# A change to a kernel

A Trainium2 kernel in Tile. Each change is traced through the code before it is run; then its result is given, and at the end why.

## The inputs

From the reference program:

~~~python
D_MODEL = 1024
BATCH = 1
SEQ = 2048
DEPTH = 1
GRID_W = 64
CTX_LEN = 256
MIX_DIM = D_MODEL
ATT_DIM = MIX_DIM // 2
CONV_DIM = MIX_DIM - ATT_DIM
HEAD_DIM = 64
N_HEADS = ATT_DIM // HEAD_DIM
NA_ROWS = 8
NA_COLS = 16
CONV_WIDTH = 31
D_FF = 4 * D_MODEL
IN_PROJ_DIM = 3 * ATT_DIM + 2 * CONV_DIM
N_MOD = 6
ROPE_BASE = 10000.0
EPS = 1e-6
kernel_name = 'hymba_na_conformer_dit_block'
_drawn_inputs = setup_inputs
def setup_inputs(seed: int = 0) -> dict:
    key = jax.random.key(seed)
    ks = jax.random.split(key, 18)
    n = jax.random.normal
    return {
        'x': n(ks[0], (BATCH, SEQ, D_MODEL), jnp.float32),
        'c': n(ks[1], (BATCH, D_MODEL), jnp.float32),
        'ctx': n(ks[2], (BATCH, CTX_LEN, D_MODEL), jnp.float32),
        'c_ctx': n(ks[3], (D_MODEL,), jnp.float32),
        'w_ada': n(ks[4], (DEPTH, D_MODEL, N_MOD * D_MODEL), jnp.float32) * (0.5 * D_MODEL ** -0.5),
        'b_ada': 0.02 * n(ks[5], (DEPTH, N_MOD * D_MODEL), jnp.float32),
        'norm1_g': 1.0 + 0.02 * n(ks[6], (DEPTH, D_MODEL), jnp.float32),
        'norm2_g': 1.0 + 0.02 * n(ks[7], (DEPTH, D_MODEL), jnp.float32),
        'w_in': n(ks[8], (DEPTH, D_MODEL, IN_PROJ_DIM), jnp.float32) * D_MODEL ** -0.5,
        'dw_kernel': n(ks[9], (DEPTH, CONV_WIDTH, CONV_DIM), jnp.float32) * CONV_WIDTH ** -0.5,
        'dw_bias': 0.02 * n(ks[10], (DEPTH, CONV_DIM), jnp.float32),
        'conv_ln_g': 1.0 + 0.02 * n(ks[11], (DEPTH, CONV_DIM), jnp.float32),
        'conv_ln_b': 0.02 * n(ks[12], (DEPTH, CONV_DIM), jnp.float32),
        'rpb': 0.5 * n(ks[13], (DEPTH, N_HEADS, 2 * NA_ROWS - 1, 2 * NA_COLS - 1), jnp.float32),
        'w_out': n(ks[14], (DEPTH, MIX_DIM, D_MODEL), jnp.float32) * MIX_DIM ** -0.5,
        'w_mlp1': n(ks[15], (DEPTH, D_MODEL, D_FF), jnp.float32) * D_MODEL ** -0.5,
        'w_mlp2': n(ks[16], (DEPTH, D_FF, D_MODEL), jnp.float32) * D_FF ** -0.5,
        'final_g': 1.0 + 0.02 * n(ks[17], (D_MODEL,), jnp.float32),
    }
def setup_inputs(seed=0):
    import zlib
    import numpy as np
    out = dict(_drawn_inputs(seed))
    spreads = {}
    factors = {'ctx': 3.104,
     'norm1_g': 8.0,
     'norm2_g': 15.718,
     'dw_bias': 24.769,
     'conv_ln_g': 36.202,
     'conv_ln_b': 39.105,
     'rpb': 7.564,
     'final_g': 22.438}
    for name, (base, spread) in spreads.items():
        noise = np.random.default_rng([zlib.crc32(name.encode()), seed]).standard_normal(out[name].shape)
        drawn = base * np.exp(spread * noise) if base else spread * noise
        out[name] = __import__('jax').numpy.asarray(drawn.astype(out[name].dtype))
    for name, factor in factors.items():
        out[name] = (out[name] * factor).astype(out[name].dtype)
    return out
~~~

## The kernel

This version passes the check below. Parts that the changes do not touch are left out, as marked.

~~~python
from collections import deque
from contextlib import ExitStack
import numpy as np
import concourse.bass as bass
import concourse.tile as tile
from concourse import mybir
from concourse.masks import make_identity
from concourse._compat import with_exitstack
F32 = mybir.dt.float32
F32R = mybir.dt.float32r
BF16 = mybir.dt.bfloat16
AF = mybir.ActivationFunctionType
ALU = mybir.AluOpType
PSUM = bass.MemoryType.PSUM
DRAM = bass.MemoryType.DRAM
P = 128
D = 1024
S = 2048
CTX = 256
ROWS, W = 32, 64
HD = 64
FF = 4096
CW = 31
PAD = CW // 2
NKR, NKC = 8, 16
NEG = -1e30
EPS = 1e-6
KD = D // P
BLK = 1024
NB = S // BLK
@with_exitstack
def hybrid_layer(ctx: ExitStack, tc: tile.TileContext, a: dict, out: bass.AP):
    nc = tc.nc
    TE, VE, SE, GE, SY = nc.tensor, nc.vector, nc.scalar, nc.gpsimd, nc.sync
    const = ctx.enter_context(tc.tile_pool(name="const", bufs=1))
    ring = ctx.enter_context(tc.tile_pool(name="ring", bufs=1))
    ps = ctx.enter_context(tc.tile_pool(name="ps", bufs=1, space=PSUM))
    dr = ctx.enter_context(tc.tile_pool(name="dr", bufs=1, space=DRAM))
    def psA(name):
        return ps.tile([P, 1024], F32, tag="A", bufs=4, name=name)
    def raw(name):
        return ring.tile([P, 1024], F32, tag="R", bufs=4, name=name)
    def wtile(name):
        return ring.tile([P, 1024], F32R, tag="W", bufs=8, name=name)
    def ttile(name):
        return ring.tile([P, 4096], F32R, tag="T", bufs=4, name=name)
    def gtile(shape, dt, name):
        return ring.tile(shape, dt, tag="G", bufs=4, name=name)
    def f(t):
        return t.bitcast(F32)
    def split_w(src_ap, kdim, name, pool_w=wtile):
        r = raw(name + "r")
        rv = r.rearrange("p (k n) -> p k n", k=kdim)
        for d, s in src_ap(rv):
            SY.dma_start(d, s)
        h, l = pool_w(name + "h"), pool_w(name + "l")
        SE.copy(h, r)
        GE.tensor_tensor(l, r, f(h), ALU.subtract)
        return h, l
    def mm3(outp, lh, ll, rh, rl, start, stop):
        TE.matmul(outp, lh, rh, start=start, stop=False)
        TE.matmul(outp, lh, rl, start=False, stop=False)
        TE.matmul(outp, ll, rh, start=False, stop=stop)
    q_d = dr.tile([4, 2, 2, P, S], F32, name="q_d")
    k_d = dr.tile([4, P, S + CTX], F32, name="k_d")
    v_d = dr.tile([S + CTX, 2 * 512], F32, name="v_d")
    at_d = dr.tile([4, P, S], F32, name="at_d")
    cv_d = dr.tile([4, P, S], F32, name="cv_d")
    xn_d = dr.tile([S, D], F32, name="xn_d")
    xm_d = dr.tile([S // 2, D], F32, name="xm_d")
    xc_d = dr.tile([CTX, D], F32, name="xc_d")
    g_d = dr.tile([4, D], F32, name="g_d")
    rp_d = dr.tile([120, 96], F32, name="rp_d")
    ZL = 120 * 96 + 96
    z_d = dr.tile([32 * ZL + 16384], F32, name="z_d")
    tf_d = dr.tile([8, 2, 32, 15 * 40], F32, name="tf_d")
    ti_d = dr.tile([8, 2, 32, 14 * 40], F32, name="ti_d")
    ident = const.tile([P, P], F32, name="ident")
    ones = const.tile([P, P], F32, name="ones")
    ones512 = const.tile([P, P], F32, name="ones512")
    epst = const.tile([P, 1], F32, name="epst")
    NV = 28
    vcol = const.tile([P, NV], F32, name="vcol")
    dwk = const.tile([P, 4, CW], F32, name="dwk")
    sil = const.tile([P, 16], F32, name="sil")
    rst = const.tile([P, 16], F32, name="rst")
    ip = ExitStack()
    pa = ip.enter_context(tc.tile_pool(name="pa", bufs=1))
    def rstd_of(dst, ss, n=D):
        SE.activation(dst, ss, AF.Sqrt, bias=epst, scale=1.0 / n)
        VE.reciprocal(dst, dst)
    vrow = gtile([P, P], F32, "vrow")
    VE.memset(vrow, 0.0)
    def kp(ap):
        return ap.rearrange("(k p) -> k p", p=P)
    rows = [(0, 8, kp(a["c"][0])), (8, 8, kp(a["c_ctx"])), (16, 4, kp(a["dw_bias"][0])),
# ... lines 97 to 114 left out
    silb = pa.tile([P, KD, P], F32, tag="m1", bufs=1, name="silb")
    VE.tensor_copy(silb.rearrange("p k (j n) -> p k j n", j=2),
                   sil.rearrange("p (j k) -> p k j", j=2).unsqueeze(3).broadcast_to([P, KD, 2, 64]))
    silh = pa.tile([P, KD, P], F32R, tag="cos", name="silh")
    sill = pa.tile([P, KD, P], F32R, tag="sin", name="sill")
# ... lines 120 to 122 left out
    def x_tile(name):
        return pa.tile([P, D], F32, tag="x", bufs=4, name=name)
# ... lines 125 to 127 left out
    gb = pa.tile([P, D], F32, tag="H", bufs=4, name="gb")
    dwr = gtile([CW, 512], F32, "dwr")
    SE.dma_start(dwr, a["dw_kernel"][0])
    for hf in (1, 0):
# ... lines 132 to 134 left out
    for kp_ in range(KD // 2):
        wt = ring.tile([P, 2, 2048], F32, tag="T", bufs=4, name=f"wa{kp_}")
# ... lines 137 to 161 left out
    def norm_mod(tiles, A, B, name, sq=None):
        n = len(tiles)
        ss = pa.tile([P, 4], F32, tag="ss", bufs=2, name=name + "ss")
        for i, xt in enumerate(tiles):
            jk = gtile([P, D], BF16, f"{name}j{i}")
            SE.activation(jk, xt, AF.Square, accum_out=ss[:, i:i + 1])
        rstd_of(ss[:, 0:n], ss[:, 0:n])
        def mod(i, eng=GE):
            xt = tiles[i]
            VE.scalar_tensor_tensor(xt, xt, ss[:, i:i + 1], A, ALU.mult, ALU.mult)
            eng.tensor_tensor(xt, xt, B, ALU.add)
        return mod
    def trans(xt, dh, dl, name):
        pt = psA(name)
        for k in range(KD):
            TE.transpose(pt[:, k * P:(k + 1) * P], xt[:, k * P:(k + 1) * P], ident)
        ptv = pt.rearrange("p (k n) -> p k n", k=KD)
        SE.copy(dh, ptv)
        VE.tensor_tensor(dl, ptv, f(dh), ALU.subtract)
    def new_T(name):
        th, tl = ttile(name + "h"), ttile(name + "l")
        return tuple(t.rearrange("p (k n) -> p k n", k=KD) for t in (th, tl))
    Ar = pa.tile([P, D], F32, name="Ar")
    Br = pa.tile([P, D], F32, name="Br")
# ... lines 186 to 196 left out
    Ac = pa.tile([P, D], F32, tag="acc", bufs=2, name="Ac")
    Bc = pa.tile([P, D], F32, tag="acc", bufs=2, name="Bc")
# ... lines 199 to 201 left out
    def bias_tables():
        rp = pa.tile([120, 96], F32, name="rp")
# ... lines 204 to 206 left out
        cm = pa.tile([64, 40], F32, name="cm")
        SY.dma_start(cm, a["colmask"])
        neg = pa.tile([64, 120], F32, name="neg")
# ... lines 210 to 213 left out
        for q in range(8):
            tb = pa.tile([64, 15, 40], F32, tag="cp", bufs=1, name=f"tb{q}")
# ... lines 216 to 225 left out
        for hf in range(2):
# ... lines 227 to 232 left out
        for hf in range(2):
            def src(rv, hf=hf):
                o = 0
                res = []
                for c0, n in segs:
                    res.append((rv[:, :, o:o + n],
                                w_in[hf * 512:(hf + 1) * 512, c0:c0 + n].rearrange("(k p) n -> p k n", p=P)))
                    o += n
                return res
            ws.append(split_w(src, 4, f"{name}_{hf}"))
        def get(k, sl):
            h, l = ws[k // 4]
            kk = k % 4
            return (h.rearrange("p (k n) -> p k n", k=4)[:, kk, sl],
                    l.rearrange("p (k n) -> p k n", k=4)[:, kk, sl])
        return get
    bg, bgp, pe_todo, pe_later = deque(), deque(), [], []
    def pump(nv, npool):
        for q, n in ((bg, nv), (bgp, npool)):
            for _ in range(n):
                if q:
                    q.popleft()()
    halo = pa.tile([P, 4, 2 * PAD], F32, name="halo")
    def conv(b, ct, Ht):
# ... lines 257 to 260 left out
        def first():
            acc = pa.tile([P, 1040], F32, tag="acc", bufs=2, name=f"acc{b}_{ct}")[:, 0:n]
            box["a"] = acc
            if on_pool:
                SE.activation(acc, Ht[:, 0:n], AF.Identity, bias=dwb[:, ct:ct + 1], scale=dwk[:, ct, 0:1])
            else:
                VE.tensor_scalar(acc, Ht[:, 0:n], dwk[:, ct, 0:1], dwb[:, ct:ct + 1], ALU.mult, ALU.add)
        def tap(j):
            acc = box["a"]
            if on_pool:
                pr = pa.tile([P, 1040], F32, tag="cp", bufs=1, name=f"cp{b}_{j}")[:, 0:n]
                SE.activation(pr, Ht[:, j:j + n], AF.Copy, scale=dwk[:, ct, j:j + 1])
                GE.tensor_tensor(acc, acc, pr, ALU.add)
            else:
                VE.scalar_tensor_tensor(acc, Ht[:, j:j + n], dwk[:, ct, j:j + 1], acc, ALU.mult, ALU.add)
            if j == CW - 1:
                SY.dma_start(cv_d[ct][:, t0:t0 + n], acc)
# ... lines 278 to 281 left out
    def ada_chunk(ch):
        box = {}
        def load(k):
            r = raw(f"wr{ch}_{k}")
            SY.dma_start(r, wada[k * P:(k + 1) * P, ch * D:(ch + 1) * D])
            box[k] = r
        def step(k):
            if k == 0:
                box["a"] = pa.tile([P, D], F32, tag="ada", bufs=1, name=f"ada{ch}")
# ... lines 291 to 302 left out
        def finish():
# ... lines 304 to 308 left out
            br = pa.tile([1, D], F32, tag="m1", bufs=1, name=f"br{ch}")
# ... lines 310 to 318 left out
    TH = [T0, None]
    def load_x_half(b, hf):
        tiles = []
        for i in range(4):
            if b == 0 and i < 3:
                xt = pa.tile([P, D], F32, tag="H", bufs=4, name=f"x{b}{hf}{i}")
            elif b == 0:
                xt = pa.tile([P, D], F32, tag="ada", bufs=1, name=f"x{b}{hf}{i}")
# ... lines 327 to 335 left out
    def trans_half(tiles, b, hf):
        T = new_T(f"t{b}{hf}")
        for i, xt in enumerate(tiles):
            sl = slice(i * P, (i + 1) * P)
            trans(xt, T[0][:, :, sl], T[1][:, :, sl], f"tr{b}{hf}{i}")
        TH[hf] = T
# ... lines 342 to 354 left out
    def ctxT(k, sl):
        return cth[k // 4][:, k % 4, sl], cth[2 + k // 4][:, k % 4, sl]
    def rope_store(b, sec, gq, hf, pt):
        nm = f"{b}{sec}{gq}{hf}"
# ... lines 359 to 362 left out
        qs = pa.tile([P, 2, 512], F32, tag="qs", bufs=1, name="qs" + nm)
        sw = gtile([P, 2, 512], F32, "sw" + nm)
        m1 = pa.tile([P, 2, 512], F32, tag="m1", bufs=1, name="m1" + nm)
        SE.activation(qs, ps2, AF.Copy, scale=(HD ** -0.5 if sec == "q" else 1.0))
# ... lines 367 to 377 left out
        for u, src in ((0, qs), (1, m1)):
# ... lines 379 to 385 left out
            for j in range(2):
                for hd in range(2):
                    for z, t in ((0, h), (1, l)):
                        SY.dma_start(
                            q_d[gq * 2 + j, hd, u][z * 64:z * 64 + 64, :].rearrange("p (h n) -> p h n", h=2)[
                                :, :, r0 * 32:r0 * 32 + 256],
                            f(t)[hd * 64:hd * 64 + 64, j])
    def v_tiles(gets, rows_, wget, gv, nm):
        pt = psA("pv" + nm)
        for i, get in enumerate(gets):
# ... lines 396 to 406 left out
    wnext = load_win(groups[0][3], "w0")
    adas = {ch: ada_chunk(ch) for ch in (2, 3, 4, 5)}
    RATE = {"u": (8, 3), "q": (6, 0), "k": (6, 1), "v": (7, 3)}
    NG = len(groups)
    for gi, (b, kind, idx, _) in enumerate(groups):
# ... lines 412 to 416 left out
        if kind == "u" and idx == 0:
            cosT = pa.tile([P, BLK], F32, tag="cos", name=f"cos{b}")
            sinT = pa.tile([P, BLK], F32, tag="sin", name=f"sin{b}")
# ... lines 420 to 422 left out
        if b == NB - 1 and kind == "q":
            xd = pa.tile([P, D], F32, tag="ada", bufs=1, name=f"xd{idx}")
            SY.dma_start(xd, xc_d[idx * P:(idx + 1) * P, :])
        if b == NB - 1 and kind == "v":
            v_tiles([lambda k, t=t: ctxT(k, slice(t * P, (t + 1) * P)) for t in range(2)], [S, S + P],
                    wget, idx, f"c{idx}")
        for hf in range(2):
            thv, tlv = TH[hf] if TH[hf] else (None, None)
            if kind == "u":
                ct = idx
                if hf == 0:
                    Ht = pa.tile([P, 1072], F32, tag="H", bufs=4, name=f"H{b}{ct}")
                    Hts[ct] = Ht
                    if b == 0:
                        GE.memset(Ht[:, 0:PAD], 0.0)
                    else:
                        VE.tensor_copy(Ht[:, 0:2 * PAD], halo[:, ct, :])
                        GE.memset(Ht[:, 2 * PAD + BLK:3 * PAD + BLK], 0.0)
                Ht = Hts[ct]
                o0 = PAD if b == 0 else 2 * PAD
                pt = psA(f"pu{b}{ct}{hf}")
                nq = 2 if gi == 0 and hf == 0 else 1
                for q_ in range(nq):
                    w_ = 512 // nq
                    for jj in (1, 0):
                        for k in range(KD):
                            lh, ll = wget(k, slice(jj * P, (jj + 1) * P))
                            mm3(pt[:, jj * 512 + q_ * w_:jj * 512 + (q_ + 1) * w_], lh, ll,
                                thv[:, k, q_ * w_:(q_ + 1) * w_], tlv[:, k, q_ * w_:(q_ + 1) * w_],
                                k == 0, k == KD - 1)
                sg = gtile([P, 512], F32, f"sg{b}{ct}{hf}")
                SE.activation(sg, pt[:, 512:1024], AF.Sigmoid)
                VE.tensor_tensor(Ht[:, o0 + hf * 512:o0 + (hf + 1) * 512], pt[:, 0:512], sg, ALU.mult)
                if hf == 1:
                    if b == 0:
                        VE.tensor_copy(halo[:, ct, :], Ht[:, PAD + BLK - 2 * PAD:PAD + BLK])
                    conv(b, ct, Ht)
            elif kind in "qk":
                pt = psA(f"p{kind}{b}{idx}{hf}")
                for j in range(2):
# ... lines 463 to 465 left out
                rope_store(b, kind, idx, hf, pt)
            else:
                for t2 in range(2):
                    def getter(tt, thv=thv, tlv=tlv):
                        sl = slice(tt * P, (tt + 1) * P)
                        return lambda k: (thv[:, k, sl], tlv[:, k, sl])
                    row = b * BLK + hf * 512 + t2 * 256
                    v_tiles([getter(2 * t2), getter(2 * t2 + 1)], [row, row + P], wget, idx, f"{b}{idx}{hf}{t2}")
            if gi == 0 and hf == 0:
                trans_half(xt1, 0, 1)
            if kind == "v" and idx == 1 and b + 1 < NB:
                if hf == 0:
                    trans_half(pend.pop("x"), b + 1, 0)
                    pend["x"] = load_x_half(b + 1, 1)
                else:
                    TH[1] = None
            if b > 0 and kind == "u" and idx == 0 and hf == 0:
                trans_half(pend.pop("x"), b, 1)
            if gi == 0 and hf == 1:
                ts_ = []
                for i in range(2):
# ... lines 487 to 490 left out
                for i in range(2):
                    mod(i)
                    SY.dma_start(xc_d[i * P:(i + 1) * P, :], ts_[i])
            if gi == 3 and hf == 0:
                bias_tables()
            todo, pe_todo[:] = list(pe_later), list(pe_todo)
            pe_later[:], pe_todo[:] = list(pe_todo), []
            for fn in todo:
                fn()
            if kind == "v" and idx == 1 and b + 1 < NB:
                pump(0, 0)
            else:
                pump(*RATE[kind])
        if kind == "v" and idx == 0 and b + 1 < NB:
            pend["x"] = load_x_half(b + 1, 0)
        if b == 0 and gi in (1, 3, 5, 7):
            bg.extend(adas[{1: 2, 3: 3, 5: 4, 7: 5}[gi]])
        if b == NB - 1 and kind == "u" and idx == 3:
            cth = [pa.tile([P, 4, 256], F32R, tag="x", bufs=4, name=f"ct{i}") for i in range(4)]
        if b == NB - 1 and kind == "q":
            i = idx
            xt = xd
            pt = psA(f"ctp{i}")
            for k in range(KD):
                TE.transpose(pt[:, k * P:(k + 1) * P], xt[:, k * P:(k + 1) * P], ident)
            for kq in range(2):
                pv_ = pt[:, kq * 512:(kq + 1) * 512].rearrange("p (k n) -> p k n", k=4)
                dh, dl = cth[kq][:, :, i * P:(i + 1) * P], cth[2 + kq][:, :, i * P:(i + 1) * P]
                SE.copy(dh, pv_)
                VE.tensor_tensor(dl, pv_, f(dh), ALU.subtract)
        if b == NB - 1 and kind == "k":
            pt = psA(f"pck{idx}")
            for j in range(2):
                for k in range(KD):
                    lh, ll = wget(k, slice(j * P, (j + 1) * P))
                    ch_, cl_ = ctxT(k, slice(0, 256))
                    mm3(pt[:, j * 512:j * 512 + 256], lh, ll, ch_, cl_, k == 0, k == KD - 1)
            kk_ = gtile([P, 2, 256], F32, f"kc{idx}")
            SE.copy(kk_, pt.rearrange("p (j n) -> p j n", j=2)[:, :, 0:256])
            for j in range(2):
                SY.dma_start(k_d[idx * 2 + j][:, S:S + CTX], kk_[:, j, :])
# ... lines 532 to 540 left out
    wo = {}
    def load_wo(i):
        n, kh = i // 2, i % 2
        def src(rv):
            return [(rv, w_out[kh * 512:(kh + 1) * 512, n * 256:(n + 1) * 256].rearrange("(k p) n -> p k n", p=P))]
        if i < 4:
            wo[i] = split_w(src, 4, f"wo{i}")
        else:
            if i % 2 == 0:
                wo["T", i // 2] = ttile(f"woT{i}")
            t = wo["T", i // 2]
            o = (i % 2) * 2048
            views = [t[:, o:o + 1024], t[:, o + 1024:o + 2048]]
            wo[i] = split_w(src, 4, f"wo{i}", lambda nm: views.pop(0))
    class Mix:
        def __init__(self, u, tiles, pool):
            self.u, self.tiles, self.pool = u, tiles, pool
        def load(self):
            u, pool = self.u, self.pool
            sl = slice(u * 256, (u + 1) * 256)
            self.ar, self.cx, self.sq = raw(f"ar{u}"), raw(f"cx{u}"), raw(f"sq{u}")
            SY.dma_start(self.cx.rearrange("p (k n) -> p k n", k=4), cv_d[:, :, sl].rearrange("k p n -> p k n"))
            SY.dma_start(self.ar.rearrange("p (k n) -> p k n", k=4), at_d[:, :, sl].rearrange("k p n -> p k n"))
            self.sums(self.cx)
        def sums(self, src):
            u, pool = self.u, self.pool
            s2 = pool.tile([P, 512], F32, tag="ms2", bufs=1, name=f"ms2{u}")
            self.s1 = pool.tile([P, 256], F32, tag="ms1", bufs=1, name=f"ms1{u}")
            GE.tensor_tensor(s2, src[:, 0:512], src[:, 512:1024], ALU.add)
            GE.tensor_tensor(self.s1, s2[:, 0:256], s2[:, 256:512], ALU.add)
        def p1(self):
            self.pt = psA(f"mx{self.u}")
            TE.matmul(self.pt[:, 0:256], ones512, self.s1, start=True, stop=True)
            c3 = self.cx.rearrange("p (k n) -> p k n", k=4)
            VE.tensor_tensor(c3, c3, self.pt[:, 0:256].unsqueeze(1).broadcast_to([P, 4, 256]), ALU.subtract)
            SE.activation(self.sq, self.cx, AF.Square)
            self.sums(self.sq)
        def p2(self):
            u, pool = self.u, self.pool
            for t in range(2):
                TE.matmul(self.pt[:, 256 + t:257 + t], self.s1[:, t * P:(t + 1) * P], ones512[:, 0:1],
                          start=True, stop=True)
            rs = pool.tile([P, 2], F32, tag="mrs", bufs=1, name=f"mrs{u}")
            rstd_of(rs, self.pt[:, 256:258], 1)
            self.dg = pool.tile([P, 2, P], F32, tag="mdg", bufs=1, name=f"mdg{u}")
            for t in range(2):
                VE.tensor_scalar(self.dg[:, t, :], ident, rs[:, t:t + 1], None, ALU.mult)
        def p3(self):
            u = self.u
            for t in range(2):
                TE.matmul(self.pt[:, 512 + t * P:512 + (t + 1) * P], ones, self.dg[:, t, :], start=True, stop=True)
            c3 = self.cx.rearrange("p (k n) -> p k n", k=4)
            VE.tensor_tensor(c3, c3, self.pt[:, 512:768].unsqueeze(1).broadcast_to([P, 4, 256]), ALU.mult)
            ah, al, ch, cl = (self.tiles(f"mt{u}{i}") for i in range(4))
            SE.copy(ah, self.ar)
            GE.tensor_tensor(al, self.ar, f(ah), ALU.subtract)
            for k in range(4):
                SE.activation(self.sq[:, k * 256:(k + 1) * 256], self.cx[:, k * 256:(k + 1) * 256],
                              AF.Silu, bias=lnb[:, k:k + 1], scale=lng[:, k:k + 1])
            VE.tensor_copy(ch, self.sq)
            VE.tensor_tensor(cl, self.sq, f(ch), ALU.subtract)
            self.hl = [(ah, al), (ch, cl)]
        def get(self, k, t):
            h, l = self.hl[k // 4]
            o = (k % 4) * 256 + t * P
            return h[:, o:o + P], l[:, o:o + P]
    SC0 = 440
    at = ExitStack()
    ap = at.enter_context(tc.tile_pool(name="ap", bufs=1))
    KT, KC, VC, QT, VT, BT = {}, {}, {}, {}, {}, {}
    def geom(g):
        if g == 0:
            return 0, 8
        if g == 7:
            return 24, 8
        return 4 * g - 4, 11
    def typ(g):
        return 0 if g == 0 else (2 if g == 7 else 1)
    def load_kc(pr):
        vc = ap.tile([P, 2, 2, P], F32R, tag="vc", bufs=2, name=f"vc{pr}")
        SY.dma_start(f(vc), v_d[S:S + CTX, pr * 256:(pr + 1) * 256].rearrange("(c p) (h s) -> p c h s", p=P, h=2))
        VC[pr] = vc
        for hd in range(2):
            r = ap.tile([P, 256], F32, tag="kcr", bufs=1, name=f"kcr{pr}{hd}")
            for dup in range(2):
                SY.dma_start(r[dup * 64:dup * 64 + 64, :], k_d[pr][hd * 64:hd * 64 + 64, S:S + CTX])
            kc = ap.tile([P, 2, 256], F32R, tag="kc", bufs=3, name=f"kc{pr}{hd}")
            VE.tensor_copy(kc[:, 0, :], r)
            GE.tensor_tensor(kc[:, 1, :], r, f(kc)[:, 0, :], ALU.subtract)
            KC[pr, hd] = kc
    def load_k(pr, hd, hf):
        if hf == 0:
            KT[pr, hd] = ttile(f"kt{pr}{hd}")
        kt = KT[pr, hd]
        r = raw(f"kr{pr}{hd}{hf}")
        for dup in range(2):
            SY.dma_start(r[dup * 64:dup * 64 + 64, :],
                         k_d[pr][hd * 64:hd * 64 + 64, hf * 1024:(hf + 1) * 1024])
        hh = kt[:, hf * 1024:(hf + 1) * 1024]
        VE.tensor_copy(hh, r)
        GE.tensor_tensor(kt[:, 2048 + hf * 1024:2048 + (hf + 1) * 1024], r, f(hh), ALU.subtract)
    def load_q(pr, hf, g):
        q = ap.tile([P, 2, 2, P], F32R, tag="q", bufs=3, name=f"q{pr}{hf}{g}")
        t0 = hf * 1024 + g * 128
        SY.dma_start(f(q), q_d[pr, :, :, :, t0:t0 + 128].rearrange("h u p n -> p h u n"))
        QT[pr, hf, g] = q
    def load_v(pr, hf, g):
        r0, nr = geom(g)
        v = ap.tile([P, 4, 2, P], F32R, tag="v", bufs=4, name=f"v{pr}{hf}{g}")
        vv = v_d[0:S, :].rearrange("(r c) n -> r c n", c=W)
        for ch in range((nr + 2) // 3):
            n = min(3, nr - 3 * ch)
            SY.dma_start(f(v)[0:n * 40, ch, :, :],
                         vv[r0 + 3 * ch:r0 + 3 * ch + n, hf * 24:hf * 24 + 40, pr * 256:(pr + 1) * 256])
        VT[pr, hf, g] = v
    def load_b(pr, hf, g, hd):
        ty = typ(g)
        key = (pr, hf, ty, hd)
        if key in BT:
            return
        h = pr * 2 + hd
        bt = ring.tile([P, 1024], F32, tag="W", bufs=8, name=f"bi{pr}{hf}{ty}{hd}")
        GE.memset(bt[:, SC0:696], 0.0)
        _, nr = geom(g)
        nw = nr * 40
        for i in range(4):
            src = (ti_d if ty == 1 else tf_d)[h, hf]
            o = (7 - i if ty == 0 else 3 - i) * 40
            SY.dma_start(bt[i * 32:(i + 1) * 32, SC0 - nw:SC0], src[:, o:o + nw])
        BT[key] = bt
    st_ = {}
    TW = psA("tw")
    TX = psA("tx")
    groups_ = [(pr, hf, g) for pr in range(4) for g in range(8) for hf in range(2)]
    NP = len(groups_)
    def qk(p, hd):
        pr, hf, g = groups_[p]
        r0, nr = geom(g)
        nw = nr * 40
        q, kt, kc = QT[pr, hf, g], KT[pr, hd], KC[pr, hd]
        s = psA(f"s{p}_{hd}")
        for z in range(2):
            win = kt[:, z * 2048:(z + 1) * 2048].rearrange("p (r c) -> p r c", c=W)[
                :, r0:r0 + nr, hf * 24:hf * 24 + 40]
            TE.matmul(s[:, 512 - nw:512], q[:, hd, 1, :], win, start=(z == 0), stop=(z == 1))
        for z in range(2):
            TE.matmul(s[:, 512:768], q[:, hd, 0, :], kc[:, z, :], start=(z == 0), stop=(z == 1))
        c0, nch = SC0 - nw, (nr + 2) // 3
        st_[p, hd] = d = {"c0": c0, "nch": nch, "nr": nr}
        bt = BT[pr, hf, typ(g), hd]
        sb = ap.tile([P, 696], F32, tag="S", bufs=7, name=f"sb{p}_{hd}")
        mx = ap.tile([P, 1], F32, tag="mx", bufs=4, name=f"mx{p}_{hd}")
        VE.tensor_tensor_reduce(sb[:, c0:696], s[:, 512 - nw:768], bt[:, c0:696], 1.0, -3e38,
                                ALU.add, ALU.max, mx)
        nm = ap.tile([P, 1], F32, tag="nm", bufs=4, name=f"nm{p}_{hd}")
        VE.tensor_scalar(nm, mx, -1.0, None, ALU.mult)
        sm = ap.tile([P, 1], F32, tag="sm", bufs=4, name=f"sm{p}_{hd}")
        pb = sb
        SE.activation(pb[:, c0:696], sb[:, c0:696], AF.Exp, bias=nm, accum_out=sm)
        d["pb"], d["sm"] = pb, sm
    def norm(p, hd):
        d = st_[p, hd]
        c0, pb = d["c0"], d["pb"]
        ri = ap.tile([P, 1], F32, tag="ri", bufs=4, name=f"ri{p}_{hd}")
        VE.reciprocal(ri, d["sm"])
        GE.tensor_scalar(pb[:, c0:696], pb[:, c0:696], ri, 1.0, ALU.mult, ALU.mult)
    def tr_win(p, hd):
        d = st_[p, hd]
        c0, nch, pb = d["c0"], d["nch"], d["pb"]
        t = TW[:, hd * 512:(hd + 1) * 512]
        for ch in range(nch):
            TE.transpose(t[0:120, ch * P:(ch + 1) * P], pb[:, c0 + 120 * ch:c0 + 120 * ch + 120], ident)
        pw = gtile([P, 4, 2, P], F32R, f"pw{p}_{hd}")
        tv = t[0:120, 0:nch * P].rearrange("p (c n) -> p c n", c=nch)
        SE.copy(pw[0:120, 0:nch, 0, :], tv)
        VE.tensor_tensor(pw[0:120, 0:nch, 1, :], tv, f(pw)[0:120, 0:nch, 0, :], ALU.subtract)
        d["pw"] = pw
    def tr_ctx(p):
        t = TX[:, 0:512]
        for hd in range(2):
            pb = st_[p, hd]["pb"]
            for ch in range(2):
                o = (2 * hd + ch) * P
                TE.transpose(t[:, o:o + P], pb[:, SC0 + P * ch:SC0 + P * ch + P], ident)
        pc = ap.tile([P, 4, 2, P], F32R, tag="pc", bufs=2, name=f"pc{p}")
        tv = t.rearrange("p (c n) -> p c n", c=4)
        SE.copy(pc[:, :, 0, :], tv)
        VE.tensor_tensor(pc[:, :, 1, :], tv, f(pc)[:, :, 0, :], ALU.subtract)
        st_[p, "pc"] = pc
    def pvm(p, hd):
        pr, hf, g = groups_[p]
        d = st_.pop((p, hd))
        nch, nr, pw, pc = d["nch"], d["nr"], d["pw"], st_[p, "pc"]
        v, vc = VT[pr, hf, g], VC[pr]
        o = TX[:, 512 + hd * 256:768 + hd * 256]
        for ch in range(nch):
            n = 40 * min(3, nr - 3 * ch)
            TE.matmul(o, v[0:n, ch, hd, :], pw[0:n, ch, :, :], start=(ch == 0), stop=False)
        for ch in range(2):
            TE.matmul(o, vc[:, ch, hd, :], pc[:, 2 * hd + ch, :, :], start=False, stop=(ch == 1))
    def fold(p):
        pr, hf, g = groups_[p]
        st_.pop((p, "pc"))
        ob = ap.tile([P, 2, 256], F32, tag="ob", bufs=1, name=f"ob{p}")
        SE.copy(ob, TX[:, 512:1024].rearrange("p (j n) -> p j n", j=2))
        t1 = ap.tile([P, 2, P], F32, tag="t1", bufs=1, name=f"t1{p}")
        t2 = ap.tile([64, 2, P], F32, tag="t2", bufs=1, name=f"t2{p}")
        if hf == 0:
            st_["ao"] = ap.tile([64, 2, 4, W], F32, tag="ao", bufs=2, name=f"ao{p}")
        ao = st_["ao"]
        GE.tensor_tensor(t1, ob[:, :, 0:P], ob[:, :, P:2 * P], ALU.add)
        GE.tensor_scalar(t2, t1[64:128], 1.0, 1.0, ALU.mult, ALU.mult)
        for h in range(2):
            GE.tensor_tensor(ao[:, h, :, hf * 32:hf * 32 + 32], t1[0:64, h].rearrange("p (r c) -> p r c", c=32),
                             t2[:, h].rearrange("p (r c) -> p r c", c=32), ALU.add)
        if hf == 1:
            st_["store"] = (at_d[pr].rearrange("(h d) n -> d h n", h=2)[:, :, g * 256:(g + 1) * 256],
                            ao.rearrange("p h r c -> p h (r c)"))
    def loads(p):
        if p + 3 < NP:
            for hd in range(2):
                load_b(*groups_[p + 3], hd)
        if p + 2 < NP:
            load_q(*groups_[p + 2])
        if p + 1 < NP:
            load_v(*groups_[p + 1])
        pr, within = p // 16, p % 16
        if pr < 3 and 8 <= within < 12:
            load_k(pr + 1, within % 2, (within - 8) // 2)
        if pr < 3 and within == 13:
            load_kc(pr + 1)
        if pr == 3 and within in (2, 4, 6, 8):
            load_wo(within // 2 + 3)
    load_kc(0)
    for hf in range(2):
        for hd in range(2):
            load_k(0, hd, hf)
    for p in range(2):
        load_q(*groups_[p])
        for hd in range(2):
            load_b(*groups_[p], hd)
    load_b(*groups_[2], 0)
    load_b(*groups_[2], 1)
    load_v(*groups_[0])
    mix0 = Mix(0, lambda nm: gtile([P, 1024], F32R, nm), ap)
    for p in range(NP + 2):
        if "store" in st_:
            SY.dma_start(*st_.pop("store"))
        if p < NP:
            loads(p)
            qk(p, 0)
        if p == NP - 1:
            mix0.load()
        if 0 <= p - 1 < NP:
            norm(p - 1, 1)
            tr_win(p - 1, 0)
        if 0 <= p - 2 < NP:
            pvm(p - 2, 0)
        if p == NP:
            load_wo(0)
            load_wo(1)
            mix0.p1()
        if p < NP:
            qk(p, 1)
            norm(p, 0)
        if 0 <= p - 1 < NP:
            tr_win(p - 1, 1)
            tr_ctx(p - 1)
        if p == NP + 1:
            mix0.p2()
        if 0 <= p - 2 < NP:
            pvm(p - 2, 1)
            fold(p - 2)
    mix0.p3()
    if "store" in st_:
        SY.dma_start(*st_.pop("store"))
    load_wo(2)
    load_wo(3)
    at.close()
    T2 = {}
    with tc.tile_pool(name="po", bufs=1) as po:
        rows_ = []
        for i, nm in ((0, "g1"), (2, "A2"), (3, "B2")):
            r = po.tile([P, D], F32, name=nm)
            SY.dma_start(r, g_d[i].partition_broadcast(P))
            rows_.append(r)
        g1, A2, B2 = rows_
        def later(t, xw):
            if t < 4:
                if t == 0:
                    T2[0, 0] = new_T("h20")
                sl = slice(t * P, (t + 1) * P)
                trans(xw, T2[0, 0][0][:, :, sl], T2[0, 0][1][:, :, sl], f"th{t}")
            elif t >= 8:
                SY.dma_start(xm_d[(t - 8) * P:(t - 7) * P, :], xw)
        prev = None
        keep = []
        mix = mix0
        for t in range(16):
            u, th_ = t // 2, t % 2
            if th_ == 0 and u < 7:
                if u % 2 == 0:
                    nmix = Mix(u + 1, lambda nm: po.tile([P, 1024], F32R, tag="mt", bufs=4, name=nm), po)
                else:
                    nmix = Mix(u + 1, lambda nm: gtile([P, 1024], F32R, nm), po)
                nmix.load()
            xt = po.tile([P, D], F32, tag="xo", bufs=2, name=f"xo{t}")
            SY.dma_start(xt, xin[t * P:(t + 1) * P, :])
            pp = psA(f"po{t}")
            for n in range(4):
                for k in range(KD):
# ... lines 852 to 854 left out
                    mm3(pp[:, n * 256:(n + 1) * 256], lh, ll,
                        wh[:, kk * 256:(kk + 1) * 256], wl[:, kk * 256:(kk + 1) * 256], k == 0, k == KD - 1)
                if u < 7 and th_ == 0 and n in (1, 2, 3):
                    (None, nmix.p1, None, nmix.p2)[n] and (None, nmix.p1, None, nmix.p2)[n]()
                if u < 7 and th_ == 1 and n == 1:
                    nmix.p3()
            if th_ == 1:
                mix = nmix
            if prev is not None:
                later(t - 1, prev)
            tm = po.tile([P, D], F32, tag="tm", bufs=1, name=f"tm{t}")
            VE.tensor_tensor(tm, pp, g1, ALU.mult)
            GE.tensor_tensor(xt, tm, xt, ALU.add)
            SY.dma_start(xn_d[t * P:(t + 1) * P, :], xt)
            if 4 <= t < 8:
                xw = po.tile([P, D], F32, tag="xk", bufs=4, name=f"xk{t}")
                keep.append(xw)
            else:
                xw = po.tile([P, D], F32, tag="xw", bufs=2, name=f"xw{t}")
            SE.activation(xw, xt, AF.Square, accum_out=rst[:, t:t + 1])
            rstd_of(rst[:, t:t + 1], rst[:, t:t + 1])
            VE.scalar_tensor_tensor(xw, xt, rst[:, t:t + 1], A2, ALU.mult, ALU.mult)
            GE.tensor_tensor(xw, xw, B2, ALU.add)
            prev = xw
        later(15, prev)
# ... lines 880 to 883 left out
    with tc.tile_pool(name="mp", bufs=1) as mp:
        g2 = mp.tile([P, D], F32, name="g2")
        SY.dma_start(g2, g_d[1].partition_broadcast(P))
        fg = mp.tile([P, D], F32, name="fg")
        SY.dma_start(fg, a["final_g"].partition_broadcast(P))
        NC = FF // 256
        def load_w1(c):
            ws = []
            for kh in range(2):
                def src(rv, kh=kh):
                    return [(rv, w1[kh * 512:(kh + 1) * 512, c * 256:(c + 1) * 256].rearrange(
                        "(k p) n -> p k n", p=P))]
                ws.append(split_w(src, 4, f"w1_{c}{kh}"))
            return ws
        def load_w2(c):
            ws = []
            for kh in range(2):
                def src(rv, kh=kh):
                    return [(rv[:, 0, :], w2[c * 256 + kh * P:c * 256 + (kh + 1) * P, :])]
                ws.append(split_w(src, 1, f"w2_{c}{kh}"))
            return ws
        def trans_next(b, hf):
            T2[b, hf] = new_T(f"h2{b}{hf}")
            for i in range(4):
                t = hf * 4 + i
                xt = mp.tile([P, D], F32, tag="xm", bufs=4, name=f"xm{t}")
                SY.dma_start(xt, xm_d[t * P:(t + 1) * P, :])
                sl = slice(i * P, (i + 1) * P)
                trans(xt, T2[b, hf][0][:, :, sl], T2[b, hf][1][:, :, sl], f"tm{t}")
        def hidden(b, c, hf, w1s):
            thv, tlv = T2[b, hf]
            pp = psA(f"ph{b}{c}{hf}")
            hh, hl = gtile([P, 2, 512], F32R, f"hh{b}{c}{hf}"), gtile([P, 2, 512], F32R, f"hl{b}{c}{hf}")
            for fc in range(2):
                pf = pp[:, fc * 512:(fc + 1) * 512]
                for k in range(KD):
                    wh, wl = w1s[k // 4]
                    o = (k % 4) * 256 + fc * P
                    mm3(pf, wh[:, o:o + P], wl[:, o:o + P], thv[:, k, :], tlv[:, k, :], k == 0, k == KD - 1)
                nm = f"{b}{c}{hf}{fc}"
                rl = mp.tile([P, 512], F32, tag="rl", bufs=2, name="rl" + nm)
                SE.activation(rl, pf, AF.Relu)
                sq = mp.tile([P, 512], F32, tag="sq", bufs=2, name="sq" + nm)
                VE.scalar_tensor_tensor(sq, pf, 0.0, rl, ALU.max, ALU.mult)
                SE.copy(hh[:, fc, :], sq)
                VE.tensor_tensor(hl[:, fc, :], sq, f(hh)[:, fc, :], ALU.subtract)
            return hh, hl
        w1n = load_w1(0)
        for b in range(NB):
            accs, xfs = [], []
            for c in range(NC):
# ... lines 935 to 940 left out
                for tt in range(8):
# ... lines 942 to 950 left out
                    if c == 0:
                        accs.append(mp.tile([P, D], F32, tag="ac", bufs=8, name=f"ac{b}{tt}"))
                        VE.tensor_copy(accs[tt], po_)
                    elif not last:
                        VE.tensor_tensor(accs[tt], po_, accs[tt], ALU.add)
                    ac = accs[tt]
                    if c == NC - 2:
                        xt = mp.tile([P, D], F32, tag="xm", bufs=4, name=f"xf{t}")
                        SY.dma_start(xt, xn_d[t * P:(t + 1) * P, :])
                        VE.tensor_tensor(ac, ac, g2, ALU.mult)
                        GE.tensor_tensor(ac, xt, ac, ALU.add)
                    if last:
                        y = mp.tile([P, D], F32, tag="y", bufs=2, name=f"y{t}")
                        VE.tensor_tensor(y, po_, g2, ALU.mult)
                        GE.tensor_tensor(ac, y, ac, ALU.add)
                        ss = mp.tile([P, 1], F32, tag="ssf", bufs=2, name=f"ssf{t}")
                        SE.activation(y, ac, AF.Square, accum_out=ss)
                        rstd_of(ss, ss)
                        VE.scalar_tensor_tensor(ac, ac, ss, fg, ALU.mult, ALU.mult)
                        SY.dma_start(out[t * P:(t + 1) * P, :], ac)
                    if last and b + 1 < NB and tt == 1:
                        trans_next(b + 1, 0)
                    if last and b + 1 < NB and tt == 5:
                        trans_next(b + 1, 1)
_INS = ['x', 'c', 'ctx', 'c_ctx', 'w_ada', 'b_ada', 'norm1_g', 'norm2_g', 'w_in', 'dw_kernel', 'dw_bias',
        'conv_ln_g', 'conv_ln_b', 'rpb', 'w_out', 'w_mlp1', 'w_mlp2', 'final_g']
def _shape_constants():
# ... lines 978 to 981 left out
    for p in range(P):
        d = p % HD
        ang = ((row if d < 32 else col) * inv[d % 16]).astype(np.float32)
        cos[p] = np.cos(ang)
        sin[p] = np.sin(ang) * (-1.0 if d % 32 < 16 else 1.0)
    cm = np.full((64, 40), NEG, np.float32)
    for c in range(64):
# ... lines 989 to 992 left out
def kernel(**inputs):
# ... lines 994 to 996 left out
    from concourse.bass_utils import run_bass_kernel_spmd as _run
    nc = _bacc.Bacc("TRN2", target_bir_lowering=False, num_devices=1)
    arrays, args = {}, {}
    named = {n: np.ascontiguousarray(inputs[n]) for n in _INS}
    named.update(_shape_constants())
    for name, arr in named.items():
        arrays[f"in_{name}"] = arr
        args[name] = nc.dram_tensor(f"in_{name}", arr.shape, _mybir.dt.from_np(arr.dtype), kind="ExternalInput").ap()
    out = nc.dram_tensor("out_0", (1, S, D), F32, kind="ExternalOutput").ap()
    with _tile.TileContext(nc, schedule_with_timeline_sim=True) as tc:
        hybrid_layer(tc, args, out[0])
    r = _run(nc, [arrays], core_ids=[0])
    return r.results[0]["out_0"]
~~~

## The check

Each version is built for the chip and then run in the instruction-level simulator with its race detector on. The run must end, and the outputs must be finite and agree with the reference within bounds. A version can fail by a data race, a semaphore race, a deadlock, NaN or inf, wrong values, a read of memory that it has not written, or a refusal by the build. The simulator fills memory that was never written with NaN and refuses most reads of bytes that still belong to an earlier tile. Tile gives a tile its slot at its first write; tiles of one tag take their slots in the order in which the code first writes them, while other ready work may be reordered; a deadlock over slots is found when the kernel is built.

## Change 1, to the kernel above

~~~diff
--- before.py
+++ after.py
@@ -685,48 +685,60 @@
             TE.matmul(s[:, 512 - nw:512], q[:, hd, 1, :], win, start=(z == 0), stop=(z == 1))
         for z in range(2):
             TE.matmul(s[:, 512:768], q[:, hd, 0, :], kc[:, z, :], start=(z == 0), stop=(z == 1))
-        c0, nch = SC0 - nw, (nr + 2) // 3
-        st_[p, hd] = d = {"c0": c0, "nch": nch, "nr": nr}
+        st_[p, hd] = {"s": s, "c0": SC0 - nw, "nw": nw, "nch": (nr + 2) // 3, "nr": nr}
+    def addmax(p, hd):
+        pr, hf, g = groups_[p]
+        d = st_[p, hd]
+        c0, nw = d["c0"], d["nw"]
         bt = BT[pr, hf, typ(g), hd]
         sb = ap.tile([P, 696], F32, tag="S", bufs=7, name=f"sb{p}_{hd}")
         mx = ap.tile([P, 1], F32, tag="mx", bufs=4, name=f"mx{p}_{hd}")
-        VE.tensor_tensor_reduce(sb[:, c0:696], s[:, 512 - nw:768], bt[:, c0:696], 1.0, -3e38,
+        VE.tensor_tensor_reduce(sb[:, c0:696], d["s"][:, 512 - nw:768], bt[:, c0:696], 1.0, -3e38,
                                 ALU.add, ALU.max, mx)
         nm = ap.tile([P, 1], F32, tag="nm", bufs=4, name=f"nm{p}_{hd}")
         VE.tensor_scalar(nm, mx, -1.0, None, ALU.mult)
-        sm = ap.tile([P, 1], F32, tag="sm", bufs=4, name=f"sm{p}_{hd}")
-        pb = sb
-        SE.activation(pb[:, c0:696], sb[:, c0:696], AF.Exp, bias=nm, accum_out=sm)
-        d["pb"], d["sm"] = pb, sm
+        d["pb"], d["nm"] = sb, nm
+    def expo(p, hd):
+        d = st_[p, hd]
+        c0, pb = d["c0"], d["pb"]
+        d["sm"] = ap.tile([P, 1], F32, tag="sm", bufs=4, name=f"sm{p}_{hd}")
+        SE.activation(pb[:, c0:696], pb[:, c0:696], AF.Exp, bias=d["nm"], accum_out=d["sm"])
+    def recip(p, hd):
+        d = st_[p, hd]
+        d["ri"] = ap.tile([P, 1], F32, tag="ri", bufs=4, name=f"ri{p}_{hd}")
+        VE.reciprocal(d["ri"], d["sm"])
     def norm(p, hd):
         d = st_[p, hd]
         c0, pb = d["c0"], d["pb"]
-        ri = ap.tile([P, 1], F32, tag="ri", bufs=4, name=f"ri{p}_{hd}")
-        VE.reciprocal(ri, d["sm"])
-        GE.tensor_scalar(pb[:, c0:696], pb[:, c0:696], ri, 1.0, ALU.mult, ALU.mult)
+        GE.tensor_scalar(pb[:, c0:696], pb[:, c0:696], d["ri"], 1.0, ALU.mult, ALU.mult)
     def tr_win(p, hd):
         d = st_[p, hd]
         c0, nch, pb = d["c0"], d["nch"], d["pb"]
         t = TW[:, hd * 512:(hd + 1) * 512]
         for ch in range(nch):
             TE.transpose(t[0:120, ch * P:(ch + 1) * P], pb[:, c0 + 120 * ch:c0 + 120 * ch + 120], ident)
-        pw = gtile([P, 4, 2, P], F32R, f"pw{p}_{hd}")
-        tv = t[0:120, 0:nch * P].rearrange("p (c n) -> p c n", c=nch)
-        SE.copy(pw[0:120, 0:nch, 0, :], tv)
-        VE.tensor_tensor(pw[0:120, 0:nch, 1, :], tv, f(pw)[0:120, 0:nch, 0, :], ALU.subtract)
-        d["pw"] = pw
+    def win_h(p, hd):
+        d = st_[p, hd]
+        nch = d["nch"]
+        d["pw"] = gtile([P, 4, 2, P], F32R, f"pw{p}_{hd}")
+        d["tv"] = TW[0:120, hd * 512:hd * 512 + nch * P].rearrange("p (c n) -> p c n", c=nch)
+        SE.copy(d["pw"][0:120, 0:nch, 0, :], d["tv"])
+    def win_l(p, hd):
+        d = st_[p, hd]
+        pw, nch = d["pw"], d["nch"]
+        VE.tensor_tensor(pw[0:120, 0:nch, 1, :], d["tv"], f(pw)[0:120, 0:nch, 0, :], ALU.subtract)
+    TC = TX[:, 0:512].rearrange("p (c n) -> p c n", c=4)
     def tr_ctx(p):
-        t = TX[:, 0:512]
         for hd in range(2):
             pb = st_[p, hd]["pb"]
             for ch in range(2):
-                o = (2 * hd + ch) * P
-                TE.transpose(t[:, o:o + P], pb[:, SC0 + P * ch:SC0 + P * ch + P], ident)
-        pc = ap.tile([P, 4, 2, P], F32R, tag="pc", bufs=2, name=f"pc{p}")
-        tv = t.rearrange("p (c n) -> p c n", c=4)
-        SE.copy(pc[:, :, 0, :], tv)
-        VE.tensor_tensor(pc[:, :, 1, :], tv, f(pc)[:, :, 0, :], ALU.subtract)
-        st_[p, "pc"] = pc
+                TE.transpose(TC[:, 2 * hd + ch, :], pb[:, SC0 + P * ch:SC0 + P * ch + P], ident)
+    def ctx_h(p):
+        st_[p, "pc"] = pc = ap.tile([P, 4, 2, P], F32R, tag="pc", bufs=2, name=f"pc{p}")
+        SE.copy(pc[:, :, 0, :], TC)
+    def ctx_l(p):
+        pc = st_[p, "pc"]
+        VE.tensor_tensor(pc[:, :, 1, :], TC, f(pc)[:, :, 0, :], ALU.subtract)
     def pvm(p, hd):
         pr, hf, g = groups_[p]
         d = st_.pop((p, hd))
@@ -738,24 +750,55 @@
             TE.matmul(o, v[0:n, ch, hd, :], pw[0:n, ch, :, :], start=(ch == 0), stop=False)
         for ch in range(2):
             TE.matmul(o, vc[:, ch, hd, :], pc[:, 2 * hd + ch, :, :], start=False, stop=(ch == 1))
-    def fold(p):
+    def out_b(p):
+        st_.pop((p, "pc"))
+        st_[p, "ob"] = ob = ap.tile([P, 2, 256], F32, tag="ob", bufs=1, name=f"ob{p}")
+        SE.copy(ob, TX[:, 512:1024].rearrange("p (j n) -> p j n", j=2))
+    def fold1(p):
+        ob = st_.pop((p, "ob"))
+        st_[p, "t1"] = t1 = ap.tile([P, 2, P], F32, tag="t1", bufs=1, name=f"t1{p}")
+        GE.tensor_tensor(t1, ob[:, :, 0:P], ob[:, :, P:2 * P], ALU.add)
+    def fold2(p):
+        st_[p, "t2"] = t2 = ap.tile([64, 2, P], F32, tag="t2", bufs=1, name=f"t2{p}")
+        GE.tensor_scalar(t2, st_[p, "t1"][64:128], 1.0, 1.0, ALU.mult, ALU.mult)
+    def fold3(p):
         pr, hf, g = groups_[p]
-        st_.pop((p, "pc"))
-        ob = ap.tile([P, 2, 256], F32, tag="ob", bufs=1, name=f"ob{p}")
-        SE.copy(ob, TX[:, 512:1024].rearrange("p (j n) -> p j n", j=2))
-        t1 = ap.tile([P, 2, P], F32, tag="t1", bufs=1, name=f"t1{p}")
-        t2 = ap.tile([64, 2, P], F32, tag="t2", bufs=1, name=f"t2{p}")
+        t1, t2 = st_.pop((p, "t1")), st_.pop((p, "t2"))
         if hf == 0:
             st_["ao"] = ap.tile([64, 2, 4, W], F32, tag="ao", bufs=2, name=f"ao{p}")
         ao = st_["ao"]
-        GE.tensor_tensor(t1, ob[:, :, 0:P], ob[:, :, P:2 * P], ALU.add)
-        GE.tensor_scalar(t2, t1[64:128], 1.0, 1.0, ALU.mult, ALU.mult)
         for h in range(2):
             GE.tensor_tensor(ao[:, h, :, hf * 32:hf * 32 + 32], t1[0:64, h].rearrange("p (r c) -> p r c", c=32),
                              t2[:, h].rearrange("p (r c) -> p r c", c=32), ALU.add)
         if hf == 1:
             st_["store"] = (at_d[pr].rearrange("(h d) n -> d h n", h=2)[:, :, g * 256:(g + 1) * 256],
                             ao.rearrange("p h r c -> p h (r c)"))
+    OPS = {"C": ctx_h, "c": ctx_l, "X": tr_ctx, "B": out_b, "f1": fold1, "f2": fold2, "f3": fold3}
+    for h_ in range(2):
+        for nm_, fn_ in (("Q", qk), ("A", addmax), ("E", expo), ("R", recip), ("N", norm), ("W", tr_win),
+                         ("H", win_h), ("L", win_l), ("V", pvm)):
+            OPS[f"{nm_}{h_}"] = lambda p, fn_=fn_, h_=h_: fn_(p, h_)
+    CYCLE = (
+        (TE, (("Q0", 0), ("Q1", 0), ("W0", 1), ("V0", 2), ("X", 1), ("W1", 1), ("V1", 2))),
+        (VE, (("A0", 0), ("L1", 2), ("A1", 0), ("R0", 0), ("L0", 1), ("c", 1), ("R1", 0))),
+        (SE, (("H1", 2), ("H0", 1), ("E0", 0), ("C", 1), ("E1", 0), ("B", 2))),
+        (GE, (("f1", 3), ("N0", 0), ("f2", 3), ("N1", 0), ("f3", 3))),
+    )
+    NEED = {"X": [("N0", 0), ("N1", 0), ("c", 1)], "C": [("X", 0), ("V0", 2), ("V1", 2)], "c": [("C", 0)],
+            "B": [("V0", 0), ("V1", 0), ("f1", 1)], "f1": [("B", 0), ("f3", 1)], "f2": [("f1", 0), ("f3", 1)],
+            "f3": [("f2", 0)]}
+    for h_ in "01":
+        NEED.update({"Q" + h_: [("A" + h_, 1)], "A" + h_: [("Q" + h_, 0), ("X", 3), ("W0", 3), ("W1", 3)],
+                     "E" + h_: [("A" + h_, 0)], "R" + h_: [("E" + h_, 0), ("N" + h_, 1)],
+                     "N" + h_: [("R" + h_, 0)],
+                     "W" + h_: [("N" + h_, 0), ("L" + h_, 1)], "H" + h_: [("W" + h_, 0), ("V" + h_, 2)],
+                     "L" + h_: [("H" + h_, 0)], "V" + h_: [("L" + h_, 0), ("c", 0), ("B", 1)]})
+    def last_of(eng, start):
+        ins = nc.cur_bb.bb.instructions
+        for i in range(len(ins) - 1, start - 1, -1):
+            if ins[i].engine == eng.engine:
+                return ins[i]
+        return None
     def loads(p):
         if p + 3 < NP:
             for hd in range(2):
@@ -783,34 +826,41 @@
     load_b(*groups_[2], 1)
     load_v(*groups_[0])
     mix0 = Mix(0, lambda nm: gtile([P, 1024], F32R, nm), ap)
-    for p in range(NP + 2):
-        if "store" in st_:
-            SY.dma_start(*st_.pop("store"))
-        if p < NP:
+    done, tails = set(), {}
+    def emit(eng, op, p):
+        n0 = len(nc.cur_bb.bb.instructions)
+        if op == "Q0":
+            if "store" in st_:
+                SY.dma_start(*st_.pop("store"))
             loads(p)
-            qk(p, 0)
-        if p == NP - 1:
-            mix0.load()
-        if 0 <= p - 1 < NP:
-            norm(p - 1, 1)
-            tr_win(p - 1, 0)
-        if 0 <= p - 2 < NP:
-            pvm(p - 2, 0)
-        if p == NP:
-            load_wo(0)
-            load_wo(1)
-            mix0.p1()
-        if p < NP:
-            qk(p, 1)
-            norm(p, 0)
-        if 0 <= p - 1 < NP:
-            tr_win(p - 1, 1)
-            tr_ctx(p - 1)
-        if p == NP + 1:
-            mix0.p2()
-        if 0 <= p - 2 < NP:
-            pvm(p - 2, 1)
-            fold(p - 2)
+            n0 = len(nc.cur_bb.bb.instructions)
+            if p == NP - 1:
+                mix0.load()
+                n0 = len(nc.cur_bb.bb.instructions)
+        if eng in tails:
+            with tc.issue_after(tails[eng]):
+                OPS[op](p)
+        else:
+            OPS[op](p)
+        tails[eng] = last_of(eng, n0)
+        done.add((op, p))
+    seqs = [(eng, deque((op, it - sh) for it in range(NP + 4) for op, sh in ops if 0 <= it - sh < NP))
+            for eng, ops in CYCLE]
+    while any(q for _, q in seqs):
+        moved = False
+        for eng, q in seqs:
+            while q:
+                op, p = q[0]
+                if any(p >= dd and (o, p - dd) not in done for o, dd in NEED[op]):
+                    break
+                q.popleft()
+                emit(eng, op, p)
+                moved = True
+        assert moved, [q[0] for _, q in seqs if q]
+    load_wo(0)
+    load_wo(1)
+    mix0.p1()
+    mix0.p2()
     mix0.p3()
     if "store" in st_:
         SY.dma_start(*st_.pop("store"))
~~~

### Trace

1. Hunks in order.
 - `qk` keeps only matmuls into `s` (PSUM tag "A", two slots free beside `TW` and `TX`).
 - `addmax`, `expo`, `recip` and `norm` split the softmax (tags S 7, mx/nm/sm/ri 4).
 - `tr_win`, `win_h`, `win_l` split the window transposes (TW, tag G 4). `tr_ctx`, `ctx_h`, `ctx_l` split the context part (TX columns 0:512, tag pc 2).
 - `fold` becomes `out_b`, `fold1`, `fold2`, `fold3` (ob, t1, t2 with one slot, ao with two).
 - `OPS`, `CYCLE`, `NEED` and `last_of` are new. The `p` loop becomes `emit` plus a greedy interleave. The store is now popped only in `emit` for "Q0" and once after the loop. `mix0.p1` and `mix0.p2` move behind the loop.

2. Which order does the greedy loop trace?
 - Round 1: Q0(0) Q1(0) | A0(0) A1(0) | E0(0) E1(0).
 - Round 2: Q0(1) Q1(1) | R0(0) R1(0) A0(1) A1(1) | nothing | N0(0) N1(0).
 - Round 3: W0(0) X(0) W1(0) Q0(2) Q1(2) | nothing | H0(0) E0(1) C(0) E1(1) H1(0).
 - Round 4: R0(1) L0(0) c(0) R1(1) A0(2) L1(0) A1(2) | N0(1) N1(1).
 - Round 5: W0(1) V0(0) X(1) W1(1) V1(0) Q0(3) Q1(3), then SE reaches B(0) and H1(1).
 - Round 6: VE goes on to A1(3); GE emits N0(2) N1(2) f1(0).
 - Round 7: TE ends with Q0(4) Q1(4).
 - Round 8: GE emits N0(3) f2(0) N1(3) f3(0) f1(1).
 So Q0(p) falls in round 2p-1 and f3(p) in round 2p+8.

3. Do the PSUM scores keep their two slots? Q0 and Q1 alternate, and `"Q" + h_: [("A" + h_, 1)]` places the reader of the same slot earlier in the trace. Closed.

4. Can a W, X or V write precede a read of older data?
 - W_h(p) needs L_h(p-1), which reads `d["tv"]`. H_h(p-1) is before L_h(p-1).
 - X(p) needs c(p-1), the last reader of `TC`.
 - V_h(p) needs B(p-1), the reader of `TX[:, 512:1024]`.
 All three regions are protected in trace order, and Tile adds the semaphores from that order.

5. Tag slots.
 - S: A(p) needs X(p-3), W0(p-3), W1(p-3). At most six live scores of seven slots.
 - nm and sm: A0(p) stands behind R1(p-1) on VE, which needed E1(p-1), so tiles four back have been read. ri: `("N" + h_, 1)`.
 - G: H_h(p) needs V_h(p-2), four tiles back. pc: C(p) needs V0(p-2), V1(p-2).
 - v: Q0(p) loads v(p+1), which takes the slot of v(p-3); V1(p-3) is in the TE iteration before.
 - q: q(p+2) replaces q(p-1), whose Q0, Q1 are done.
 - ob and t1: B needs f1(p-1), f1 needs f3(p-1).
 No cycle over these slots.

6. Bias tiles: Q0(p) demands only A0(p-1), yet `load_b` for p+3 may take a slot read by A1(p-1), as at within 13 (tile twelve replaces tile four). By step 2, A1(p-1) was emitted in round 2p-2, before Q0(p). Closed.

7. Names and operands. `V` pops `st_[p, hd]` only after L and c, and c follows X, so X and W have read it. `out_b` pops `(p, "pc")` after V0 and V1. GE ops touch only `pb`, `ob`, `t1`, `t2`, `ao` in SBUF, as the Trainium skill's PSUM page requires of GpSimd. Each op leaves an instruction on its engine, so `last_of` finds one. The `issue_after` edges point backward in the trace and cannot close a ring on their own.

8. Stores, steady state. `fold3` for odd p (hf == 1) sets `st_["store"]`, a single key. For p = 1, f3(1) is in round 10 and Q0(6) in round 11 pops it; f3(3) comes in round 14. For p = 31, f3 is in round 70, the pop at Q0(36) in round 71, the next set in round 74. `ao` with two slots is reused at f3(p+3), later than the pop. The middle is sound.

9. Stores, last trips. NP = 64, so the last Q0 is Q0(63), round 125. The store from f3(57), round 122, is popped at Q0(62), round 123. f3(59) is in round 126, f3(61) in round 130, f3(63) in round 134. Are these rounds forced? X(61) and Q0(63) lie in one TE run, as A0(62), L1(60) and B(59) are already done. f3(59) follows N1(62) on GE, which needs R1(62), which follows c(61) on VE, which needs C(61), which needs X(61). So Q0(63) is traced before f3(59).

10. After Q0(63) nothing pops until the `if "store" in st_:` behind the loop. f3(59) sets the key, f3(61) overwrites it, f3(63) overwrites it again; one DMA goes out, for p = 63. The old loop popped at the head of every trip through p = NP + 1, and so issued 59 and 61. With pr = 3, p = 59 is g = 5 and p = 61 is g = 6. Hence head pair 3 of `at_d`, columns 1280 to 1791, is never written; no other printed line writes `at_d`.

11. Who reads those columns? `Mix(5).load` takes columns 1280:1536 and `Mix(6).load` takes 1536:1792 through `at_d[:, :, sl]`, all four pairs. The DMA puts unwritten bytes into `self.ar`; `SE.copy(ah, self.ar)` and the projection matmuls use them. DRAM that was never written holds NaN in the simulator.

12. Remaining places. `mix0.load` at Q0(63) reads columns 0:256, stored long before. R tiles are first written cx, ar, wo0r, wo1r, sq, as before. `p1` then `p2` keep the order of `s1`. `z_d`, `tf_d` and `ti_d` are untouched; the partly left out helpers play no part.

13. Forecast: the interleave's slots and orderings hold, but two stores are dropped on every schedule, since the loss is fixed while tracing. The first failure is the read of never written `at_d` columns by Mix 5.

Verdict before the run: it reads memory that it has not written, or goes out of bounds (chance of passing: 3 in 100).

### Result

The version produced NaN or inf.

~~~text
NonfiniteError: at_d_69 has 32768 nan elements, 25%
~~~

## Trying a fix

Steps 9 to 11 found this fault. The load in `Mix` reads 4 * 128 * 256 = 131072 elements of `at_d`; the message's 32768, 25%, is one head pair of it, as in pair 3, columns 1280:1536, the store of `f3(59)` that `f3(61)` overwrites.

~~~diff
--- before.py
+++ after.py
@@ -830,7 +830,7 @@
     def emit(eng, op, p):
         n0 = len(nc.cur_bb.bb.instructions)
+        if op in ("Q0", "f3") and "store" in st_:
+            SY.dma_start(*st_.pop("store"))
         if op == "Q0":
-            if "store" in st_:
-                SY.dma_start(*st_.pop("store"))
             loads(p)
             n0 = len(nc.cur_bb.bb.instructions)
~~~

`f3(60)` now issues the store of 59 and `f3(62)` that of 61; the line behind the loop issues 63. Each precedes the next odd `f3`, so no key is overwritten. Steady trips still pop at `Q0`. The `ao` slot of 58 and 59 is reused at `f3(62)`, after its store. No tile or space is added. The run stopped at the NaN, so a wrong value or race behind it is the remaining risk, and a small one. Chance of passing: 88 in 100.

The patched version passed the check.

The pass confirms that the stores of 59 and 61 were all that this check found missing; the patched version was not run on a chip. The patch cures the fault and keeps the interleave. It leaves the single key, and a store waits for the next `f3` or `Q0`, or for the line behind the loop. The numbers of the try hold against the printed lines.

## Why change 1 failed

An entry that is overwritten while the kernel is traced issues no DMA, and no semaphore or schedule can bring it back. The rule comes from the code: `st_["store"]` holds one pending store, so each must be popped before the next odd `fold3`. The old loop kept to this by popping at each trip head through p = NP + 1, and once after. A chip would be harmed too: those attention results never reach the DRAM tile, and Mix takes whatever the bytes hold.

The trace in hindsight. The forecast was right about the cause, the unwritten `at_d` columns; the run reports them as NaN. Steps 9 and 10 decided it, and step 11's reader fits the share that the message gives.

Step 2, "Q0(p) falls in round 2p-1": false for p = 0 and 1, which fall in rounds 1 and 2. Its "f3(p) in round 2p+8" fails for p = 61, 62 and 63, which come in rounds 128, 129 and 131.

Step 7, "GE ops touch only `pb`, `ob`, `t1`, `t2`, `ao`": `norm` also reads `ri`, which is in SBUF too, so the conclusion about PSUM stands.

Step 6, "tile twelve replaces tile four" for a slot read by A1(p-1): tile four, counted from 0, is read by A0(12); A1(12) reads tile five, replaced by thirteen.

Step 9, "f3(61) is in round 130, f3(63) in round 134": no N ops remain, so they come in rounds 128 and 131, still after Q0(63) in 125.

The first result shows one head pair's block missing, and the loss of the second store rests on the trace; the patched version's pass supports the slot and ordering steps in the simulator only.

To carry over. When a loop that flushes a single pending entry is replaced by an interleaved schedule, count the producers traced after the last flush point and check that no entry is overwritten before it is issued.
